# A change to a kernel

A Trainium2 kernel in raw Bass. Each change is traced through the code before it is run; then its result is given, and at the end why.

## The inputs

From the reference program:

~~~python
D_MODEL = 1024
BATCH = 1
SEQ = 1024
DEPTH = 2
CONV_WIDTH = D_MODEL // 2
CONV_HEADS = 8
CONV_K = 3
POOL_WIDTH = D_MODEL // 2
POOL_WINDOWS = (2, 4, 8, 16)
POOL_GROUPS = len(POOL_WINDOWS)
POOL_GROUP_DIM = POOL_WIDTH // POOL_GROUPS
MIX_WIDTH = CONV_WIDTH + POOL_WIDTH
IN_COLS = 4 * CONV_WIDTH + 2 * POOL_WIDTH
NORM_EPS = 1e-6
DEPTH_2 = 1
CHUNK = 64
Q_BLOCK = 128
GMLP_BLOCK = 128
A_GROUPS = 4
A_GDIM = 64
A_WIDTH = A_GROUPS * A_GDIM
B_HEADS = 4
B_QK_DIM = 64
B_V_DIM = 2 * B_QK_DIM
B_WIDTH = B_HEADS * B_V_DIM
C_HEADS = 4
C_HEAD_DIM = 64
C_WIDTH = C_HEADS * C_HEAD_DIM
IDX_HEADS = 8
IDX_DIM = 32
TOPK_MAX = 256
MIX_WIDTH_2 = A_WIDTH + B_WIDTH + C_WIDTH
FFN_HIDDEN = -(-8 * D_MODEL // (3 * 256)) * 256
OFF_A_U = 0
OFF_A_V = OFF_A_U + A_WIDTH
OFF_B_Q = OFF_A_V + A_WIDTH
OFF_B_K = OFF_B_Q + B_HEADS * 2 * B_QK_DIM
OFF_B_V = OFF_B_K + B_HEADS * 2 * B_QK_DIM
OFF_C_Q = OFF_B_V + B_WIDTH
OFF_C_K = OFF_C_Q + C_WIDTH
OFF_C_V = OFF_C_K + C_WIDTH
def setup_inputs(seed=0):
    out = dict(first_inputs(seed))
    for name, value in second_inputs(seed + 1).items():
        if name != "x":
            out[name + "_2"] = value
    return out
def setup_inputs(seed=0):
    import zlib
    import numpy as np
    out = dict(_drawn_inputs(seed))
    spreads = {}
    factors = {'gmlp_b_s_2': 3.404,
     'gmlp_ln_g_2': 7.49,
     'gmlp_ln_b_2': 37.571,
     'lam_q1_2': 4.993,
     'lam_k1_2': 3.666,
     'lam_k2_2': 3.278,
     'diff_subln_g_2': 5.303,
     'ln1_b_2': 2.675,
     'ln2_b_2': 2.84}
    for name, (base, spread) in spreads.items():
        noise = np.random.default_rng([zlib.crc32(name.encode()), seed]).standard_normal(out[name].shape)
        drawn = base * np.exp(spread * noise) if base else spread * noise
        out[name] = jnp.asarray(drawn.astype(out[name].dtype))
    for name, factor in factors.items():
        out[name] = (out[name] * factor).astype(out[name].dtype)
    return out
~~~

## The kernel

This version passes the check below. Parts that the changes do not touch are left out, as marked.

~~~python
import math
from contextlib import ExitStack, contextmanager
import concourse.bass as bass
from concourse import mybir
FP32 = mybir.dt.float32
FP32R = mybir.dt.float32r
INT32 = mybir.dt.int32
BF16 = mybir.dt.bfloat16
ALU = mybir.AluOpType
ACT = mybir.ActivationFunctionType
AX = mybir.AxisListType
P = 128
D = 1024
T = 1024
KT = D // P
TT = T // P
HALF = 512
LAYERS = 2
CW = D // 2
CB = CW // P
TAPS = 3
WINDOWS = (2, 4, 8, 16)
PAD = 8
# ... lines 24 to 94 left out
def bits_in_unit(n):
    at = sum(BITS_IN_V) + sum(k for n_, k in BITS_IN_UNIT.items() if n_ < n)
    return range(at, at + BITS_IN_UNIT.get(n, 0))
# ... lines 98 to 112 left out
        self.sem, self.base = sem, base
    def at(self, n):
        return self.sem, self.base + n
class Tally:
    def __init__(self, eng, sem, start=0):
        self.eng, self.sem, self.n, self.off = eng, sem, start, 0
# ... lines 119 to 138 left out
def build(nc, x, c, w_ada, b_ada, g_pre, w_in, w_conv, w_pool, pool_scale, w_out, g_post,
# ... lines 140 to 149 left out
    x_one = nc.dram_tensor("x_one", [P, KT, T], FP32).ap()
    w_ada_v = w_ada.rearrange("l (p t) n -> l p t n", t=KT)
    with ExitStack() as ctx:
# ... lines 153 to 172 left out
        mod = sb("mod", [P, LAYERS, 3 * KT])
        pre_gain = sb("pre_gain", [P, LAYERS, KT])
        post_gain = sb("post_gain", [P, LAYERS, KT])
# ... lines 176 to 192 left out
        with over() as t:
            xT = t("xT", [P, KT, T])
            yT = t("yT", [P, KT, T])
            u_buf = t("u_buf", [P, T])
            cu = t("cu", [P, TAPS - 1 + T])
            conv = t("conv", [P, T])
            gate_buf = t("gate_buf", [P, T])
            p_buf = t("p_buf", [P, PAD + T])
            win_a = t("win_a", [P, PAD + T])
            win_b = t("win_b", [P, PAD + T])
            gp_buf = t("gp_buf", [P, T])
            wpool_sb = t("wpool_sb", [P, LAYERS * len(WINDOWS), P])
# ... lines 205 to 207 left out
        with over() as t:
# ... lines 209 to 212 left out
            for n, w in enumerate((TAPS - 1 + T, T, T, PAD + T, PAD + T, PAD + T, T)):
# ... lines 214 to 299 left out
        late_piece, late_sum = [sq, sq_sum], sq_odd
        ada_sum, shift_sum = conv, u_buf
        scale_row, shift_row = cu[0:1, TAPS - 1:TAPS - 1 + T], p_buf[0:1, PAD:PAD + T]
        x_junk = [u_buf[:], gate_buf[:], gp_buf[:], sq[:], sq_odd[:], win_a[:, PAD:], win_b[:, PAD:], p_buf[:, PAD:]]
        bank = [ctx.enter_context(nc.psum_tensor(f"pair{i}", [P, T], FP32)) for i in range(4)]
# ... lines 305 to 324 left out
        o_copied, sq_ready, sq_added = sem("o_copied"), sem("sq_ready"), sem("sq_added")
# ... lines 326 to 329 left out
        late_used, late_col, late_taken = sem("late_used"), sem("late_col"), sem("late_taken")
# ... lines 331 to 339 left out
        ROW_G_PRE = ROW_B_ADA + LAYERS * 3 * KT
        ROW_G_POST = ROW_G_PRE + LAYERS * KT
        ROW_CONV = ROW_G_POST + LAYERS * KT
        ROW_PSCALE = ROW_CONV + LAYERS * TAPS * CB
        N_ROWS = ROW_PSCALE + LAYERS * CB
# ... lines 345 to 349 left out
        U_IDX = LAYERS * UL
# ... lines 351 to 360 left out
        SP_X, SP_MIX = 4 * LAYERS * KT, (4 * LAYERS + 2) * KT
# ... lines 362 to 383 left out
        x_stored, x_again = Again(c_loaded, 16), Again(lam_loaded, 16 * 4)
# ... lines 385 to 402 left out
        def half(a):
            return slice(a * HALF, (a + 1) * HALF)
        def x_square(k):
            return (u_buf, conv, gate_buf, cu[:, TAPS - 1:])[k // 2][:, half(k % 2)]
# ... lines 407 to 449 left out
        def p1_buf(p):
            return rstd2_diag[:, half(p % 2)]
        def down_weight(hi, a, n):
            if a < 2:
                return (early_hi if hi else early_lo)[:, a, 0:n]
            return (w_hi if hi else w_lo)[(U_DOWN + a) % 2][:, 0:n]
        def f_tile(hi, f):
            g = max(n for n in range(len(GROUPS)) if F_AT[n] <= f)
            k = f - F_AT[g]
            if g == 0:
                return (act_hi if hi else act_lo)[:, 2 * k:2 * k + 2, half(0)]
            a = ((f_hi, f_lo), (act_hi, act_lo))[1 - g % 2][0 if hi else 1]
            return a[:, k, :].rearrange("p (h t) -> p h t", h=2)
        def down_tiles(a):
            return GROUPS[a // KT]
        def u_blocks(l):
            return l * UL + P1_LOOP + 2
        def u_out(l):
            return u_blocks(l) + 2 * LP
        def last_of(l):
# ... lines 470 to 482 stand in the diff
        def b_slot(hi, g):
            n = SLOT_OF[g % BLOCKS]
            if n == 4:
                return (spare_hi if hi else spare_los[g // BLOCKS])[:]
            return (w_hi if hi else w_lo)[n // 2][:, KB * (n % 2):KB * (n % 2 + 1), :]
        def b_total(g):
            n, at = SLOT_OF[g % BLOCKS], KB * (1 - g // BLOCKS)
            return wpool_sb[:, at:at + KB, :] if n == 4 else w_total[:, KB * n:KB * (n + 1), :]
        def b_raw(row, part):
            return w_raw[row][:, KB * part:KB * (part + 1), :]
        def b_source(i):
            return ((0, 0), (1, 1), (0, 1))[i]
        def b_free(eng, p, i):
            g = MS * p + i
            n = g % BLOCKS
            if SLOT_BEFORE[n] is not None:
                eng.wait_ge(*b_done.at(g - n + SLOT_BEFORE[n] + 1))
            elif SLOT_OF[n] < 4:
                eng.wait_ge(unit_done, 2 + u_blocks(p // LP) - 1 + SLOT_OF[n] // 2)
        def b_landed(eng, p, row):
# ... lines 503 to 509 left out
        D_RAW = {d: d_halves(xT[:, 2 * n], xT[:, 2 * n + 1]) for n, d in enumerate((T4, T1, T2, T3))}
# ... lines 511 to 514 left out
        ROW1 = (cu[:, TAPS - 1:], p_buf[:, PAD:], gate_buf[:])
        ROW2 = (win_b[:, PAD:], gp_buf[:], cu[:, TAPS - 1:])
# ... lines 517 to 534 left out
        def _(sp):
# ... lines 536 to 550 left out
                sp.wait_ge(*b_lo.at(MS * p + 3))
            def load_blocks(p):
                for row, r in enumerate(PAIR_ROLES[kind_of(p)]):
                    l = p // LP
                    if p % LP:
                        blocks_used(p - 1)
                    else:
                        sp.wait_ge(hi_ready, 1 + u_blocks(l) + row)
                        sp.wait_ge(lo_ready, 1 + u_blocks(l) + row)
                    sp.dma_start(w_raw[row][:], w_in_of(l, turn_of(p) - CB * l, r)).then_inc(raw_loaded[row], 16)
            def load_late(l, m):
                s_, t = divmod(KT + m, KT)
                layer, third = divmod(ADA_EARLY + s_, 3)
                if m >= LATE_RING:
                    sp.wait_ge(late_used, KT + m - LATE_RING + 1)
                sp.wait_ge(y_conv, 1 + CB * (l + 1))
                sp.wait_ge(y_pool, 1 + CB * (l + 1))
                sp.dma_start(late_ring[m % LATE_RING], w_ada_v[layer, :, t, third * D:(third + 1) * D])\
                  .then_inc(late_ready(m)[0], 16)
            def load_out(l, n):
                if n < 2:
# ... lines 572 to 580 stand in the diff
                load(l * UL + P1_UNITS + n, n % 2, w_out_v[l, :, :, n % KT * P:(n % KT + 1) * P])
            for l in range(LAYERS):
                for q in range(P1_LOOP):
                    if l == 0 and q == 1:
                        for t in range(KT):
                            sp.wait_ge(x_tile[t], 16)
                            sp.dma_start(act_region[:, KT + t, :], w_ada_v[0, :, t, 0:D]).then_inc(shift_loaded[t], 16)
                    if l == 0 and q == 2:
                        sp.dma_start(wpool_sb[:, 0:CB, :], w_pool[0].rearrange("g c d -> c g d")).then_inc(small_loaded, 16)
                    load_in(l, l * UL + q, q % 2, 0, HALF_ORDER[q // P1_ROLES][q % P1_ROLES])
                for row, r in enumerate(PAIR_ROLES[0]):
                    load(u_blocks(l) - 2 + row, row, w_in_of(l, 1, r))
                for p in range(LP * l, LP * (l + 1)):
                    load_blocks(p)
                for n in range(2 * KT):
# ... lines 596 to 603 stand in the diff
                        sp.dma_start(vw_raw[:, 4 * s_:4 * s_ + 4, :],
                                     w_in_2v[:, 4 * s_:4 * s_ + 4, OFF_B_V:OFF_B_V + HALF]).then_inc(vw_loaded[s_], 16)
            sp.wait_ge(hi_ready, 1 + U_IDX)
            sp.wait_ge(lo_ready, 1 + U_IDX)
            sp.dma_start(w_raw[0][:, :, 0:IN_W - OFF_I_K], w_in_2v[:, :, OFF_I_K:IN_W])\
              .then_inc(raw_loaded[0], 16)
            load(U_IDX + 1, 1, w_in_2v[:, :, OFF_I_Q:OFF_I_Q + P])
            sp.wait_ge(x_even, KT // 2 * 2 * LAYERS)
            sp.wait_ge(x_odd, KT // 2 * 2 * LAYERS)
            sp.dma_start(x_mid[:, :, half(1)], xT[:, :, half(1)]).then_inc(x_kept, 16)
            load(U_IDX + 2, 0, w_in_2v[:, :, OFF_I_Q + P:OFF_I_K])
            def unit_load(n):
                u = U_PROJ + n
                sp.wait_ge(hi_ready, 1 + u)
                if n < 2:
                    sp.wait_ge(lo_ready, 1 + u)
                else:
                    sp.wait_ge(pool_lo, n - 1)
                src = w_in_2v[:, :, UNIT_COLS[n]:UNIT_COLS[n] + P] if n < N_UNITS else \
                    w_out_2v[:, :, (n - N_UNITS) % KT * P:((n - N_UNITS) % KT + 1) * P]
                sp.dma_start(w_raw[u % 2][:], src).then_inc(raw_loaded[u % 2], 16)
# ... lines 625 to 732 left out
        def _(pool):
# ... lines 734 to 740 left out
            own.did(g.memset(cu[:, 0:TAPS - 1], 0.0))
            for b in (p_buf, win_a, win_b):
                own.did(g.memset(b[:, 0:PAD], 0.0))
# ... lines 744 to 766 left out
                    .then_inc(late_loaded[n % 2], 16)
            pool.wait_ge(late_used, KT)
            def y_sum(l, a, ks):
                for k in ks:
                    pool.wait_ge(sq_ready, (2 * l + a) * KT + k + 1)
                    if k == 0:
                        pool.wait_ge(rstd_spread, 2 if l == 0 else 6)
                        i = g.tensor_copy(sq_sum[:, half(a)], sqs[0][:, half(a)])
                    else:
                        pool.wait_ge(sq_added, (2 * l + a) * (KT - 1) + k)
                        i = g.tensor_tensor(sq_sum[:, half(a)], sq_sum[:, half(a)], sqs[k % 2][:, half(a)], ALU.add)
                    i.then_inc(sq_added, 1)
            def x_odds(l, a, ks):
                for k in ks:
                    pool.wait_ge(y_scaled, (2 * l + a) * (KT // 2) + k // 2 + 1)
                    g.tensor_tensor(xT[:, k, half(a)], xT[:, k, half(a)], yT[:, k, half(a)], ALU.add).then_inc(x_odd, 1)
            for l in range(LAYERS):
                for n in range(KT - 2):
                    pool.wait_ge(s_hi, (4 * l + 2) * KT + n + 1)
                    k = Y_ORDER[n]
                    g.tensor_tensor(act_lo[:, k, half(0)], yT[:, k, half(0)], f32(act_hi[:, k, half(0)]), ALU.subtract)\
# ... lines 788 to 800 stand in the diff
                pool.wait_ge(hi_ready, 1 + u + 2)
                g.tensor_tensor(w_lo[u % 2][:], w_raw[u % 2][:], f32(w_hi[u % 2][:]), ALU.subtract)\
                    .then_inc(pool_lo, 1)
            for n in range(2):
                unit_lo(n)
            for s_ in range(2):
                pool.wait_ge(vw_hi_done, 3 + s_)
                g.tensor_tensor(vw_lo[:, 4 * s_:4 * s_ + 4, :], vw_raw[:, 4 * s_:4 * s_ + 4, :],
                                f32(vw_hi[:, 4 * s_:4 * s_ + 4, :]), ALU.subtract).then_inc(vw_lo_done, 1)
                unit_lo(2 + s_)
            pool.wait_ge(score_added, 4 * len(ROUNDS))
            g.iota(dist_bias[:], pattern=[[-1, T]], base=T - P, channel_multiplier=1,
                   allow_small_or_imprecise_dtypes=True).then_inc(dist_iota, 1)
            unit_lo(4)
            pool.wait_ge(dist_signed, 2)
            g.memset(dist_bias[0:CHUNK, T - CHUNK:T], MASKED).then_inc(dist_ready, 1)
            for n in range(5, N_UNITS):
                unit_lo(n)
            pool.wait_ge(c_taken, TT - 1)
            for n in range(N_UNITS, N_UNITS + 2):
# ... lines 821 to 842 left out
        def _(act):
# ... lines 844 to 892 left out
            def x_squares(a, ks):
                for k in ks:
                    x_updated(0, a, k)
                    A(x_square(k), xT[:, k, half(a)], ACT.Square).then_inc(xsq_ready, 1)
            def x_hi(a, ks):
                for k in ks:
                    x_updated(1, a, k)
                    A(act_hi[:, k, half(a)], xT[:, k, half(a)], ACT.Copy).then_inc(s_hi, 1)
# ... lines 901 to 908 left out
            def role(l, j, r, split=False):
                n = CB * l + j
                if r == 0:
                    act.wait_ge(c_used, 1 + n)
                    A(u_buf[:], bank[0][:], ACT.Copy).then_inc(u_copied, 1)
                if r == 3:
                    act.wait_ge(y_conv, 1 + n)
                    A(gate_buf[:], bank[3][:], ACT.Silu).then_inc(gate_done, 1)
                if r == 4:
# ... lines 918 to 921 left out
                    if split:
                        A(p_buf[:, PAD + HALF:], bank[0][:, half(1)], ACT.Copy).then_inc(p_copied, 1)
                    else:
                        A(p_buf[:, PAD:], bank[0][:], ACT.Copy).then_inc(p_copied, 1)
                if r == 5:
                    act.wait_ge(y_pool, 1 + n)
                    if split:
                        act.wait_ge(gp_half, 2 * l + 1)
                        A(gp_buf[:, half(0)], gp_buf[:, half(0)], ACT.Silu).then_inc(gp_half, 1)
                        A(gp_buf[:, half(1)], bank[1][:, half(1)], ACT.Silu).then_inc(gp_done, 1)
                    else:
                        A(gp_buf[:], bank[1][:], ACT.Silu).then_inc(gp_done, 1)
            def p_first(l):
                act.wait_ge(unit_done, 2 + l * UL + 1)
                act.wait_ge(pooled, 1 + CB * l)
                A(p_buf[:, PAD:PAD + HALF], bank[0][:, half(1)], ACT.Copy).then_inc(p_half, 1)
            def gp_first(l):
                act.wait_ge(unit_done, 2 + l * UL + 2)
                act.wait_ge(y_pool, 1 + CB * l)
                A(gp_buf[:, half(0)], bank[1][:, half(1)], ACT.Copy).then_inc(gp_half, 1)
            def diff_round(l, d, k):
# ... lines 943 to 951 left out
                b = {T2: mod[:, l, KB + k:KB + k + 1], T3: ln_b_diff[:, k:k + 1]}.get(d)
# ... lines 953 to 997 left out
            def gate_half(p):
                act.wait_ge(*row1_made.at(p + 1))
                A(gate_buf[:, half(1)], gate_buf[:, half(1)], ACT.Silu).then_inc(gate_done, 1)
            def gp_silu(p):
                act.wait_ge(*row2a_made.at(p + 1))
                act.wait_ge(*row2b_made.at(p + 1))
                A(gp_buf[:], gp_buf[:], ACT.Silu).then_inc(gp_done, 1)
# ... lines 1005 to 1058 left out
                        b_round(p + 1, 3)
                y1_hi(l, KT - 2)
                out1_hi(l, 1)
                y1_hi(l, KT - 1)
            for r, row in enumerate((scale_row, shift_row)):
                act.wait_ge(row_summed, r + 1)
                A(row, bank[(3, 1)[r]][0:1, :], ACT.Copy).then_inc(row_copied, 1)
                act.wait_ge(raw_loaded[r], 16)
                A(w_hi[r][:], w_raw[r][:], ACT.Copy).then_inc(hi_ready, 1)
                if r == 0:
                    act.wait_ge(par_ready, 2)
                    A(lam[:], lam[:], ACT.Exp).then_inc(lam_exp, 1)
            act.wait_ge(mod_ready, 1)
            in_hi(0, 0, range(KT))
            for l in range(LAYERS):
                base, out0 = l * UL, l * UL + P1_UNITS
                for q in range(P1_ROLES):
                    hi_at(base + q + 2)
                    if q == 0:
                        p_first(l)
                    if q == 1:
# ... lines 1080 to 1088 stand in the diff
                        x_squares(1, range(4 * (q - 1), 4 * q))
                    if l and q == 2:
                        act.dma_start(x_one[:, :, half(1)], xT[:, :, half(1)]).then_inc(x_stored.sem, 16)
                    if l and q == 3:
                        root(4, 1)
                    if l and q == 4:
                        in_hi(1, 1, range(3))
                    if l and q == 5:
                        in_hi(1, 1, range(3, KT))
                act.wait_ge(small_loaded, 16 * (l + 1))
                for q, r in enumerate(HALF_ORDER[1]):
                    hi_at(base + P1_ROLES + q + 2)
                    role(l, 0, r, split=True)
                block_turns(l)
                own.did(A(table[:], ones[:, 0:1], ACT.Sqrt))
                for d in range(KT):
                    hi_at(out0 + d + 2)
                    o_taken(l, 0, d)
                    if d < 2:
                        y_hi(l, 1, range(4 * d, 4 * d + 4))
                for d in range(KT):
# ... lines 1110 to 1115 left out
                    if l == 0 and d == 2:
                        act.dma_start(x_one[:, :, half(0)], xT[:, :, half(0)]).then_inc(x_stored.sem, 16)
# ... lines 1118 to 1123 left out
                    if l and d == 2:
                        act.dma_start(x_mid[:, :, half(0)], xT[:, :, half(0)]).then_inc(x_kept, 16)
# ... lines 1126 to 1469 left out
        def _(dve):
            v = nc.vector
            own = Tally(dve, dve_own)
            for s_ in (c_used, y_conv, pooled, y_pool, f_mul, late_taken):
                dve.sem_inc(s_, 1)
            dve.sem_inc(lo_ready, 2)
            for t in range(TT):
                dve.wait_ge(xT_done, t + 1)
                v.tensor_copy(xT[:, :, t * P:(t + 1) * P], bank[1 + t % 2][:].rearrange("p (k c) -> p k c", c=P))\
# ... lines 1479 to 1536 left out
            def pre(l):
                own.did(v.scalar_tensor_tensor(pre_gain[:, l], mod[:, l, KT:2 * KT], 1.0,
                                               params[:, ROW_G_PRE + l * KT:ROW_G_PRE + (l + 1) * KT],
                                               ALU.add, ALU.mult))
            def post(l):
                own.did(v.tensor_tensor(post_gain[:, l], mod[:, l, 2 * KT:3 * KT],
                                        params[:, ROW_G_POST + l * KT:ROW_G_POST + (l + 1) * KT], ALU.mult))
            pre(0)
            def late_pieces(j, ts):
                for t in ts:
                    dve.wait_ge(late_loaded[t % 2], j * (8 * KT) + 16 * (t // 2 + 1))
                    ada_add(late_sum, late_piece[t % 2][:], t, late_used)
                    dve.wait_ge(late_used, j * KT + t + 1)
            def late_add(m):
                s_, t = divmod(KT + m, KT)
                dve.wait_ge(*late_ready(m))
                ada_add(late_sums[s_], late_ring[m % LATE_RING], t, late_used)
                dve.wait_ge(late_used, KT + m + 1)
            def late_take(s_):
                dve.wait_ge(late_col, s_ + 2)
                at = (ADA_EARLY + s_) * KT
                v.tensor_tensor(mod_all[:, at:at + KT], late_columns[s_], params[:, ROW_B_ADA + at:ROW_B_ADA + at + KT],
                                ALU.add).then_inc(late_taken, 1)
                dve.wait_ge(late_taken, s_ + 2)
# ... lines 1561 to 1569 left out
            def in_scale(l, a, ks):
                dve.wait_ge(rstd_spread, 1 + a if l == 0 else (4, 6)[a])
                for k in ks:
                    v.scalar_tensor_tensor(yT[:, k, half(a)], xT[:, k, half(a)], pre_gain[:, l, k:k + 1],
# ... lines 1574 to 1584 left out
            def y_normed(l, a, ks):
                dve.wait_ge(rstd_spread, 2 + ((1, 3), (5, 6))[l][a])
                dve.wait_ge(o_copied, (2 * l + a + 1) * KT)
                for k in ks:
# ... lines 1589 to 1592 left out
                    else:
                        own.did(i)
                        v.tensor_tensor(xT[:, k, half(a)], xT[:, k, half(a)], yT[:, k, half(a)], ALU.add)\
                            .then_inc(x_even, 1)
            def x_lo(a, ks):
                for k in ks:
                    dve.wait_ge(s_hi, SP_X + a * KT + k + 1)
                    v.tensor_tensor(act_lo[:, k, half(a)], xT[:, k, half(a)], f32(act_hi[:, k, half(a)]), ALU.subtract)\
                        .then_inc(s_lo, 1)
            def role(l, j, r, between=None, step=None):
# ... lines 1603 to 1605 left out
                if r == 1 and step != 1:
                    dve.wait_ge(u_copied, n + 1)
                    v.tensor_tensor(cu[:, TAPS - 1:], bank[1][:], u_buf[:], ALU.mult).then_inc(c_used, 1)
                if r == 1 and step != 0:
                    dve.wait_ge(c_used, 1 + n + 1)
                    tap = ROW_CONV + l * TAPS * CB
                    own.did(v.tensor_scalar(conv[:], cu[:, 0:T], col(tap), None, ALU.mult))
                    for k in range(1, TAPS):
                        own.did(v.scalar_tensor_tensor(conv[:], cu[:, k:k + T], col(tap + k * CB), conv[:],
                                                       ALU.mult, ALU.add))
                if r == 2:
                    v.tensor_tensor(conv[:], bank[2][:], conv[:], ALU.mult).then_inc(b_used, 1)
                    dve.wait_ge(b_used, n + 1)
                if r == 3:
                    dve.wait_ge(gate_done, 1 + n + 1)
                    v.tensor_tensor(yT[:, bass.ds(j, 1), :].rearrange("p a t -> p (a t)"), conv[:], gate_buf[:],
                                    ALU.mult).then_inc(y_conv, 1)
                if r == 4:
                    dve.wait_ge(p_copied, 1 + n + 1)
                    own.did(v.tensor_tensor(win_a[:, PAD:], p_buf[:, PAD:], p_buf[:, PAD - 1:PAD - 1 + T], ALU.add))
                    src, dst = win_a, win_b
                    for k in range(len(WINDOWS) - 1):
                        s = 2 << k
                        own.did(v.scalar_tensor_tensor(dst[:, PAD:], src[:, PAD - s:PAD - s + T],
                                                       win_on[:, k, bass.ds(j, 1)], src[:, PAD:],
                                                       ALU.mult, ALU.add))
                        src, dst = dst, src
                        if between and k == 1:
                            between()
                    own.did(v.tensor_tensor(src[:, PAD:PAD + 16], src[:, PAD:PAD + 16],
                                            win_fix[:, bass.ds(j, 1), :].rearrange("p a t -> p (a t)"), ALU.mult))
                    v.scalar_tensor_tensor(win_a[:, PAD:], src[:, PAD:], win_inv[:, bass.ds(j, 1)], p_buf[:, PAD:],
                                           ALU.mult, ALU.subtract).then_inc(pooled, 1)
                    dve.wait_ge(pooled, 1 + n + 1)
                if r == 5:
                    dve.wait_ge(gp_done, 1 + n + 1)
                    dve.wait_ge(mixed, 1 + n + 1)
                    v.scalar_tensor_tensor(yT[:, bass.ds(CB + j, 1), :].rearrange("p a t -> p (a t)"), bank[2][:],
                                           col(ROW_PSCALE + l * CB), gp_buf[:], ALU.mult, ALU.mult)\
                        .then_inc(y_pool, 1)
                    if l == 0:
# ... lines 1647 to 1653 stand in the diff
                v.tensor_tensor(D_RAW[T2][k], y11, D_RAW[T1][k], ALU.subtract).then_inc(y_diff.sem, 1)
                dve.wait_ge(*y_diff.at(4 * (KB * l + k) + 2))
                v.tensor_tensor(D_RAW[T4][k], y10, D_RAW[T2][k], ALU.subtract).then_inc(y_diff.sem, 1)
                v.tensor_tensor(D_RAW[T3][k], y11, y01, ALU.subtract).then_inc(y_diff.sem, 1)
            def diff_low(l, d, k):
                dve.wait_ge(*y_diff_hi.at(d_count(l, d, k)))
                b = {T2: mod[:, l, KB + k:KB + k + 1], T3: ln_b_diff[:, k:k + 1]}.get(d)
                o, hi = D_LO[d][k], f32(D_HI[d][k])
                if b is None:
                    i = v.tensor_tensor(o, D_RAW[d][k], hi, ALU.subtract)
                else:
                    i = v.scalar_tensor_tensor(o, D_RAW[d][k], b, hi, ALU.add, ALU.subtract)
                i.then_inc(y_diff_lo.sem, 1)
            def b_sum(p, n):
                g = MS * p + 3 + n
                b_free(dve, p, 3 + n)
                if n:
                    dve.wait_ge(*b_summed.at(4 * p + n))
                else:
                    b_landed(dve, p, 0)
                    b_landed(dve, p, 1)
# ... lines 1675 to 1703 left out
            def stage(p, step):
                n, j, l, kind = turn_of(p), turn_of(p) % CB, p // LP, kind_of(p)
                if kind == 0:
                    tap = ROW_CONV + l * TAPS * CB + j
                    if step == 0:
# ... lines 1709 to 1711 left out
                        v.tensor_tensor(cu[:, TAPS - 1:], win_b[:, PAD:], cu[:, TAPS - 1:], ALU.mult).then_inc(c_used, 1)
                        dve.wait_ge(c_used, 1 + n + 1)
                        own.did(v.tensor_scalar(conv[:], cu[:, 0:T], params[:, tap:tap + 1], None, ALU.mult))
                    if step == 1:
                        for k in range(1, TAPS):
                            own.did(v.scalar_tensor_tensor(conv[:], cu[:, k:k + T], params[:, tap + k * CB:tap + k * CB + 1],
                                                           conv[:], ALU.mult, ALU.add))
                if kind == 1:
                    if step == 0:
                        dve.wait_ge(*row1_kept.at(p + 1))
                        dve.wait_ge(*row1_made.at(p + 1))
                        own.did(v.tensor_tensor(win_a[:, PAD:], p_buf[:, PAD:], p_buf[:, PAD - 1:PAD - 1 + T], ALU.add))
                    src, dst = ((win_a, win_b), (win_b, win_a))[step % 2]
                    for k in ((0,), (1, 2), ())[step]:
                        s = 2 << k
                        own.did(v.scalar_tensor_tensor(dst[:, PAD:], src[:, PAD - s:PAD - s + T],
                                                       win_on[:, k, j:j + 1], src[:, PAD:], ALU.mult, ALU.add))
                        src, dst = dst, src
                    if step == 2:
                        own.did(v.tensor_tensor(win_b[:, PAD:PAD + 16], win_b[:, PAD:PAD + 16], win_fix[:, j, :], ALU.mult))
                        v.scalar_tensor_tensor(win_a[:, PAD:], win_b[:, PAD:], win_inv[:, j:j + 1], p_buf[:, PAD:],
                                               ALU.mult, ALU.subtract).then_inc(pooled, 1)
                        dve.wait_ge(pooled, 1 + n + 1)
                if kind == 2:
                    if step == 0:
                        dve.wait_ge(*row2a_made.at(p + 1))
                        v.tensor_tensor(conv[:], cu[:, TAPS - 1:], conv[:], ALU.mult).then_inc(b_used, 1)
                    if step == 1:
                        dve.wait_ge(b_used, n + 1)
                        dve.wait_ge(gate_done, 1 + n + 1)
                        v.tensor_tensor(yT[:, j, :], conv[:], gate_buf[:], ALU.mult).then_inc(y_conv, 1)
# ... lines 1743 to 1747 left out
            def pool_out(p):
# ... lines 1749 to 1752 left out
                v.scalar_tensor_tensor(yT[:, CB + j, :], mix_bank(p)[:], params[:, at:at + 1], gp_buf[:],
# ... lines 1754 to 1818 left out
            lo_at(0)
            dve.wait_ge(ada_col, 2)
            own.did(v.tensor_tensor(mod_all[:, 0:KT], shift_cols, params[:, ROW_B_ADA:ROW_B_ADA + KT], ALU.add))
            dve.wait_ge(ada_col, 3)
            v.tensor_tensor(mod_all[:, 0:KT], mod_all[:, 0:KT], shift_row_cols, ALU.add).then_inc(mod_ready, 1)
            dve.wait_ge(mod_ready, 1)
            in_lo(0, 0, range(4))
            lo_at(1)
            in_lo(0, 0, range(4, KT))
            for l in range(LAYERS):
                base, out0 = l * UL, l * UL + P1_UNITS
                if l == 0:
                    for q in range(P1_ROLES):
                        lo_at(base + q + 2)
                        if q == 0:
                            in_scale(0, 1, range(KT))
                        if q in (1, 2):
                            in_lo(0, 1, range(4 * (q - 1), 4 * q))
                        if q >= 3:
                            late_pieces(0, range(2 * (q - 3), 2 * (q - 2)))
# ... lines 1839 to 1844 stand in the diff
                    lo_at(base + 4)
                    y_normed(0, 1, range(6, KT))
                    lo_at(base + 5)
                    rooted(4, 1)
                    in_scale(1, 1, range(2))
                    for k in range(2, KT):
                        in_lo(1, 1, range(k - 2, k - 1))
                        in_scale(1, 1, range(k, k + 1))
                        if k == 2:
                            lo_at(base + 6)
                        if k == 4:
                            lo_at(base + 7)
                    in_lo(1, 1, range(KT - 2, KT))
                dve.wait_ge(s_lo, (4 * l + 2) * KT)
                own.did(v.tensor_tensor(ln_b_diff[:], mod[:, l, KB:KT], mod[:, l, 0:KB], ALU.subtract))
                for q, r in enumerate((4, None, 1, 2, 3, 5)):
                    if l == 0 or q != 1:
                        lo_at(base + P1_ROLES + q + 2)
                    if r == 3:
                        y_diffs(l, 0)
                        dve.wait_ge(*y_diff.at(4 * KB * l + 4))
                    if r == 5:
                        y_diffs(l, 1)
                    role(l, 0, r, (lambda: lo_at(base + P1_ROLES + 3)) if l and q == 0 else None)
                    if l == 0 and r is None:
                        late_pieces(0, range(6, KT))
                block_turns(l)
                if l == 0:
# ... lines 1873 to 1905 stand in the diff
                            in_lo(1, 0, range(4))
                        if d == 6:
                            in_lo(1, 0, range(4, KT))
                    else:
                        if d in (2, 3):
                            x_lo(0, range(4 * (d - 2), 4 * (d - 1)))
                        if d in (5, 6):
                            s_ = d - 5
                            dve.wait_ge(vw_hi_done, 1 + s_)
# ... lines 1915 to 1920 stand in the diff
                    x_lo(1, range(k - 2, k - 1))
            x_lo(1, range(KT - 2, KT))
            dve.wait_ge(lam_exp, 1)
            own.did(v.tensor_tensor(lam[:, 0:1], lam[:, 1:2], lam[:, 0:1], ALU.subtract))
            own.did(v.tensor_scalar(lam[:, 0:1], lam[:, 0:1], LAM_INIT, None, ALU.subtract))
            own.did(v.tensor_scalar(sub_gain[:], params2[:, ROW2_SUB:N_ROWS2], 1.0 - LAM_INIT, None, ALU.mult))
            own.did(v.memset(bit_val[:], 1))
            own.did(v.tensor_tensor(bit_val[:, 0:BITS], bit_val[:, 0:BITS], bit_no[:, 0:BITS],
                                    ALU.logical_shift_left))
            lo_next(U_IDX, 0, 2, 0)
            dve.wait_ge(iwT_done, 1)
            v.tensor_scalar(index_w[:], bank[3][:, 0:TT * 64].rearrange("p (t c) -> p t c", c=64)[:, :, ID:ID + IH],
                            (IH * ID) ** -0.5, None, ALU.mult).then_inc(iw_ready, 1)
            dve.wait_ge(iw_ready, 1)
            m = 0
            for n, (i, a, w, hh) in enumerate(ROUNDS):
                sc = score[:, sel_at(i) + a:sel_at(i) + a + w]
                for g in range(4):
                    dve.wait_ge(relu_done, m + 1)
                    h = 4 * hh + g
# ... lines 1941 to 2464 left out
        def _(pe):
# ... lines 2466 to 2600 left out
                    if 2 < k < kt - 1:
                        row(1, k - 3)
                for k in range(kt - 4, kt):
                    row(1, k)
            def split_at(n, k, low):
                if low:
                    pe.wait_ge(s_lo, n + k + 1)
                else:
                    pe.wait_ge(s_hi, n + k + 1)
            def mixing(l, j):
                n = CB * l + j
                pe.wait_ge(pooled, 1 + n + 1)
                pe.wait_ge(b_used, n + 1)
                pe.wait_ge(wpool_ready, n + 1)
                for h in range(2):
                    i = mm(bank[2][:, h * HALF:(h + 1) * HALF], wpool_now,
                           win_a[:, PAD + h * HALF:PAD + (h + 1) * HALF], start=True, stop=True)
                i.then_inc(mixed, 1)
                if l == 0:
                    pe.wait_ge(late_used, (j + 1) * KT)
# ... lines 2621 to 2626 stand in the diff
                token_cols(sqs[1], bank[3], a, False, True).then_inc(stat_done, 1)
            def late_row(s_):
                pe.wait_ge(late_used, (s_ + 1) * KT)
                columns(late_sums[s_], late_columns[s_]).then_inc(late_col, 1)
            def x_stat(a, k0):
                for k in (k0, k0 + 1):
                    pe.wait_ge(xsq_ready, a * KT + k + 1)
                    for t in range(TT // 2):
                        i = mm(bank[3][:, a * HALF + t:a * HALF + t + 1], x_square(k)[:, t * P:(t + 1) * P], ones[:, 0:1],
                               start=k == 0 and t == 0, stop=k == KT - 1 and t == TT // 2 - 1)
                if k == KT - 1:
                    i.then_inc(stat_done, 1)
            def in_product(p, i):
                g = MS * p + i
                pe.wait_ge(*b_hi.at(g + 1))
                pe.wait_ge(*b_lo.at(g + 1))
                l = p // LP
                first = 1 + CB * l + 1
                if p % LP == 0:
                    if i == 0:
                        pe.wait_ge(y_pool, first)
                    if i == 1:
                        pe.wait_ge(gate_done, first)
                        pe.wait_ge(late_taken, 2)
# ... lines 2651 to 2685 left out
            def block_mixing(p):
# ... lines 2687 to 2689 left out
                for h in range(2):
                    i_ = mm(mix_bank(p)[:, half(h)], wpool_now, win_a[:, PAD + h * HALF:PAD + (h + 1) * HALF],
# ... lines 2692 to 2730 left out
            for l in range(LAYERS):
# ... lines 2732 to 2758 left out
                                      second=lambda: pe.wait_ge(gp_half, 2 * l + 1))
                        continue
                    if r == 4:
                        pe.wait_ge(p_half, l + 1)
                    if r == 1:
                        pe.wait_ge(gp_half, 2 * l + 1)
                    if r == 0:
                        pe.wait_ge(p_copied, 1 + CB * l + 1)
                    if r == 5:
                        pe.wait_ge(c_used, 1 + CB * l + 1)
                    half_product(base + P1_ROLES + q, r % SPLIT, 1,
                                 (lambda k, low: split_at((4 * l + 1) * KT, k, low)) if q == 0 else None)
                mixing(l, 0)
                block_turns(l)
                pe.wait_ge(p_copied, 1 + CB * l + CB)
                for d in range(KT):
                    if d == 1:
                        pe.wait_ge(gp_done, 1 + CB * l + CB)
                    if d >= 2:
                        pe.wait_ge(o_copied, 2 * l * KT + d - 1)
                    if d < 2:
# ... lines 2780 to 2793 stand in the diff
                    chain_spread = None
                    if d == 1:
                        chain_spread = lambda: spread(0, 3 if l == 0 else 7)
                    if l == 0 and d in (3, 4):
                        chain_spread = (lambda: x_stat(0, 2)) if d == 3 else (lambda: x_stat(0, 6))
# ... lines 2799 to 2806 stand in the diff
                        spread(0, 4)
            def v_chunk(n, between=(), middle=None):
                g, t = divmod(n, TT)
                o = bank[g][:, half(t % 2)]
                if n < 2:
                    pe.wait_ge(o_copied, 4 * KT - 1)
                else:
                    pe.wait_ge(vc_copied, n - 1 if n <= TT + 1 else TT + 2 * (n - 1 - TT))
                for k in range(KT):
                    if n == 0:
                        split_at(SP_X, k, False)
                    if t == 0 and k % 4 == 0:
                        pe.wait_ge(vw_hi_done, 2 * g + k // 4 + 1)
                        pe.wait_ge(vw_lo_done, 2 * g + k // 4 + 1)
                    if middle and k == KT // 2:
                        middle()
                    for c_, (x_, w) in enumerate(((act_hi, vw_hi), (act_hi, vw_lo), (act_lo, vw_hi))):
                        if n == 0 and c_ == 2:
                            split_at(SP_X, k, True)
                        i_ = mm(o, x_[:, k, t * P:(t + 1) * P], w[:, k, :], start=(k == 0 and c_ == 0),
                                stop=(k == KT - 1 and c_ == 2))
# ... lines 2828 to 2868 left out
            pe.wait_ge(y_scaled, 2 * LAYERS * (KT // 2))
# ... lines 2870 to 3173 left out
~~~

## The check

Each version is built for the chip and then run in the instruction-level simulator with its race detector on. The run must end, and the outputs must be finite and agree with the reference within bounds. A version can fail by a data race, a semaphore race, a deadlock, NaN or inf, wrong values, a read of memory that it has not written, or a refusal by the build. The simulator fills memory that was never written with NaN and refuses most reads of bytes that still belong to an earlier tile. The race detector takes semaphore waits and drains, with what follows from them, as order. Queue order serves between TensorE's matmuls and transposes, except in the row-tile case below; on another engine it does not order a compute instruction's write after an earlier compute instruction's read, whatever the distance. It also counts as data races, when nothing orders them, two engines on one PSUM bank and 32-partition quadrant, reads included; two matmuls from different row tiles of one tiling mode into one bank and quadrant; and two Pool instructions in which different Q7 cores both read or both write the same 16 partitions, the cores being counted from each operand's start partition. A wait on an engine's compute instruction covers its earlier compute instructions. Most reads of SBUF or PSUM bytes last written under another tensor's name are refused, padding included.

## Change 1, to the kernel above

~~~diff
--- before.py
+++ after.py
@@ -470,13 +470,13 @@
             return LP * (l + 1) - 1
         LATE = 3 * KT
         LATE_RING = 6
-        LATE_AT = ({1: (0,), 2: (1, 2, 3), 3: (4, 5, 6), 4: (7, 8, 9), 5: (10, 11, 12), 6: (13, 14, 15)},
-                   {d: (15 + d,) if d < KT - 1 else (22, 23) for d in range(1, KT)})
-        LATE_LOAD = ({3: (0, 1, 2, 3), 5: (4, 5, 6), 6: (7, 8, 9), 7: (10, 11, 12), 8: (13, 14, 15)},
-                     {3: (16, 17), 4: (18, 19), 5: (20,), 6: (21,), 7: (22,), 8: (23,)})
-        late_ring = [win_a[:, PAD:], win_b[:, PAD:], p_buf[:, PAD:], u_buf[:], conv[:], gate_buf[:]]
-        late_sums = [late_sum, gp_buf, cu[:, TAPS - 1:], gp_buf]
-        late_columns = [bank[3][:, 0:KT], bank[3][:, 0:KT], bank[2][:, 0:KT], bank[3][:, 0:KT]]
+        LATE_AT = ({1: (0, 1), 2: (2, 3), 3: (4, 5), 4: (6, 7), 5: (8, 9), 6: (10, 11), 7: (12, 13), KT + 2: (14, 15)},
+                   {1: (16, 17), 2: (18,), 3: (19, 20), 4: (21,), 5: (22, 23)})
+        LATE_LOAD = ({2: (0, 1), 3: (2, 3), 4: (4, 5), 6: (6, 7), 7: (8, 9), 8: (10, 11), 9: (12, 13), 10: (14, 15)},
+                     {3: (16, 17), 4: (18, 19), 5: (20, 21), 6: (22,), 7: (23,)})
+        late_ring = [conv[:], gate_buf[:], win_a[:, PAD:], win_b[:, PAD:], p_buf[:, PAD:], u_buf[:]]
+        late_sums = [late_sum, cu[:, TAPS - 1:], gp_buf, gp_buf]
+        late_columns = [bank[3][:, a * HALF:a * HALF + KT] for a in (0, 0, 1, 1)]
         def late_ready(m):
             return x_tile[m % LATE_RING], 16 * (3 + m // LATE_RING)
         Y_ORDER = (0, 1, 2, 4, 5, 6, 7, 3)
@@ -572,9 +572,10 @@
                     blocks_used(last_of(l))
                     sp.dma_start(w_raw[n][:], w_out_v[l, :, :, n * P:(n + 1) * P]).then_inc(raw_loaded[n], 16)
                     return
-                if n == 2:
+                if n in (KT, KT + 3):
+                    a = half(n // (KT + 1))
                     sp.wait_ge(*b_done.at(MS * last_of(l) + 5))
-                    sp.dma_start(xT[:], x_one).then_inc(x_again.sem, 16)
+                    sp.dma_start(xT[:, :, a], x_one[:, :, a]).then_inc(x_again.sem, 16)
                 if l == 0 and n == KT:
                     sp.wait_ge(*b_done.at(BLOCKS))
                     sp.dma_start(wpool_sb[:, CB:, :], w_pool[1].rearrange("g c d -> c g d")).then_inc(small_loaded, 16)
@@ -596,8 +597,8 @@
                     load_out(l, n)
                     for m in LATE_LOAD[l].get(n, ()):
                         load_late(l, m)
-                    if l == LAYERS - 1 and n in (KT + 1, KT + 3):
-                        s_ = (n - KT - 1) // 2
+                    if l == LAYERS - 1 and n in (KT + 2, KT + 3):
+                        s_ = n - KT - 2
                         sp.wait_ge(late_col, 5)
                         sp.wait_ge(y_conv, 1 + CB * LAYERS)
                         sp.wait_ge(y_pool, 1 + CB * LAYERS)
@@ -788,13 +789,14 @@
                      .then_inc(s_lo, 1)
                 y_sum(l, 0, range(KT - 1))
                 y_sum(l, 1, range(1))
-                pool.wait_ge(*x_again.at(16 * (l + 1)))
+                pool.wait_ge(*x_again.at(16 * (2 * l + 1)))
                 x_odds(l, 0, (1,))
                 y_sum(l, 1, range(1, 2))
                 x_odds(l, 0, (3, 5))
                 y_sum(l, 1, range(2, 3))
                 x_odds(l, 0, (7,))
                 y_sum(l, 1, range(3, KT - 1))
+                pool.wait_ge(*x_again.at(16 * (2 * l + 2)))
                 x_odds(l, 1, range(1, KT, 2))
             def unit_lo(n):
                 u = U_PROJ + n
@@ -1080,9 +1082,9 @@
                         gp_first(l)
                     if l == 0 and q in (1, 2):
                         in_hi(0, 1, range(4 * (q - 1), 4 * q))
-                    if l == 0 and q == 3:
+                    if l == 0 and q < KT // 2:
                         act.wait_ge(xT_ready, TT)
-                        act.dma_start(x_one, xT[:]).then_inc(x_stored.sem, 16)
+                        act.dma_start(x_one[:, 2 * q:2 * q + 2, :], xT[:, 2 * q:2 * q + 2, :]).then_inc(x_stored.sem, 16)
                     if l and q == 0:
                         root(3, 1)
                     if l and q in (1, 2):
@@ -1647,7 +1649,7 @@
                         late_take(0)
             def y_diffs(l, k):
                 if k == 0:
-                    dve.wait_ge(*x_stored.at((16, 48)[l]))
+                    dve.wait_ge(*x_stored.at((64, 96)[l]))
                 y00, y01, y10, y11 = (yT[:, KB * n + k, half(a)] for n in range(2) for a in range(2))
                 v.tensor_tensor(D_RAW[T1][k], y01, y00, ALU.subtract).then_inc(y_diff.sem, 1)
                 dve.wait_ge(*y_diff.at(4 * (KB * l + k) + 1))
@@ -1839,6 +1841,7 @@
                 else:
                     lo_at(base + 2)
                     rooted(3, 1)
+                    dve.wait_ge(*x_again.at(32))
                     y_normed(0, 1, range(2))
                     lo_at(base + 3)
                     y_normed(0, 1, range(2, 6))
@@ -1873,33 +1876,34 @@
                     dve.wait_ge(late_taken, 2)
                     post(0)
                 for d in range(KT):
+                    if l == 0 and d == KT - 1:
+                        late_take(1)
                     lo_at(out0 + d + 2)
                     if d < 2:
                         y_lo(l, 1, range(4 * d, 4 * d + 4))
                     for m in LATE_AT[l].get(d, ()):
                         late_add(m)
-                    if l == 0 and d == KT - 1:
-                        late_take(1)
                 for d in range(KT):
+                    if l and d == 0:
+                        late_take(3)
+                        post(1)
                     lo_at(out0 + KT + d + 2)
                     if d == 0:
-                        late_take(2 + l)
-                        if l == 0:
-                            pre(1)
-                        else:
-                            post(1)
-                    if d == 0:
                         rooted(1 if l == 0 else 5, 0)
-                        dve.wait_ge(*x_again.at(16 * (l + 1)))
+                        dve.wait_ge(*x_again.at(16 * (2 * l + 1)))
                         y_normed(l, 0, range(2))
                     if d == 1:
                         y_normed(l, 0, range(2, 6))
                     if d == 2:
                         y_normed(l, 0, range(6, KT))
+                    for m in LATE_AT[l].get(KT + d, ()):
+                        late_add(m)
                     if l == 0:
                         if d == 3:
                             rooted(2, 0)
                         if d == 4:
+                            late_take(2)
+                            pre(1)
                             in_scale(1, 0, range(6))
                         if d == 5:
                             in_scale(1, 0, range(6, KT))
@@ -1915,6 +1919,7 @@
                             v.tensor_tensor(vw_lo[:, 4 * s_:4 * s_ + 4, :], vw_raw[:, 4 * s_:4 * s_ + 4, :],
                                             f32(vw_hi[:, 4 * s_:4 * s_ + 4, :]), ALU.subtract).then_inc(vw_lo_done, 1)
             rooted(6, 1)
+            dve.wait_ge(*x_again.at(64))
             for k in range(KT):
                 y_normed(1, 1, range(k, k + 1))
                 if k >= 2:
@@ -2621,6 +2626,8 @@
                     pe.wait_ge(gate_done, 1 + n + 1)
                     columns(late_sum, bank[3]).then_inc(late_col, 1)
             def y_stat(l, a, chain):
+                if a:
+                    pe.wait_ge(late_taken, 4 + l)
                 pe.wait_ge(sq_added, (2 * l + a + 1) * (KT - 1))
                 token_cols(sq_sum, bank[3], a, True, False)
                 pe.wait_ge(sq_ready, (2 * l + a + 1) * KT)
@@ -2780,14 +2787,13 @@
                         if d == 1:
                             out1_pair(l)
                         continue
-                    if l == 0 and d == KT - 1:
+                    if l == 0 and d == KT - 2:
                         late_row(1)
                     half_product(out0 + d, d % 2, 0, (lambda k, low: split_at((4 * l + 2) * KT, k, low)) if d == 0 else None)
                 pe.wait_ge(y_pool, 1 + CB * l + CB)
                 pe.wait_ge(gate_done, 1 + CB * l + CB)
-                if l == 0:
-                    pe.wait_ge(late_taken, 3)
-                late_row(2 + l)
+                if l:
+                    late_row(3)
                 for d in range(KT):
                     if d >= 2:
                         pe.wait_ge(o_copied, (2 * l + 1) * KT + d - 1)
@@ -2799,8 +2805,10 @@
                     half_product(out0 + KT + d, d % 2, 1, (lambda k, low: split_at((4 * l + 3) * KT, k, low)) if d == 0 else None,
                                  between=chain_spread)
                     if d == 0:
-                        pe.wait_ge(late_taken, 4 + l)
+                        pe.wait_ge(late_taken, 3)
                         y_stat(l, 0, 1)
+                    if l == 0 and d == 3:
+                        late_row(2)
                     if l == 0 and d in (2, 3):
                         x_stat(0, 4 * (d - 2))
                     if l == 0 and d == 4:
~~~

### Trace

1. Diff in order.
 - `LATE_AT`/`LATE_LOAD`: new turns for pieces 0 to 23. `late_ring` is reordered, `late_sums[1..3]` become cu, gp_buf, gp_buf, and `late_columns` are now all in bank[3], halves 0, 0, 1, 1.
 - `load_out`: x_again becomes two half DMAs per layer, at n=8 and n=11.
 - vw loads: n=9, 11 become n=10, 11.
 - Pool: x_again waits become 16·(2l+1) and 16·(2l+2).
 - ACT: the x_one store becomes four DMAs at q=0..3. `y_diffs` waits 64/96.
 - DVE: x_again waits 32 and 64 are added, and `late_take` calls move.
 - PE: `y_stat` waits late_taken for a=1, and `late_row` calls move.

2. Ring feed, layer 0. Pieces 0,1 load at n=2 and are used at d=1. Pieces 6,7 load at n=6 and wait late_used 9 and 10, which come from pieces 0,1 at d=1. They are used at d=4, after `lo_at(out0+6)`. Pieces 12,13 load at n=9, wait for 6,7 (d=4), and are used at d=7 after `lo_at(out0+9)`. Pieces 14,15 load at n=10, wait for 8,9 (d=5), and are used at second-loop d=2. No cycle appears.

3. Layer 1. Piece 16 uses slot 4 and 17 slot 5, loaded at n=3. With `LATE_AT` d=1, `lo_at(out0+3)` needs the n=3 unit load and the pieces follow it. Pieces 22,23 load at n=6 and 7, wait for 16 and 17, and are used at d=5 after unit 7. This closes.

4. Are sums clobbered? s_=1 (pieces 0..7) accumulates in cu, and `late_row(1)` at PE d=6 waits late_used 16, reached at d=4. `x_square(6)` overwrites cu only after xT updates, which DVE makes after `late_take(1)` has waited late_col 3. s_=2 sits in gp_buf until `late_row(2)` after PE d=3; DVE `late_take(2)` at d=4 waits late_col 4. s_=3 reuses gp_buf in layer 1, later than that. Closed.

5. Do conv, gate_buf and u_buf as ring slots meet `x_squares`? Their last layer-0 pieces are 12, 13 and 11, read by DVE by d=7. The squares wait on x_even/x_odd, which descend from later DVE work. Closed by `x_updated`'s producers, though that helper's body is left out.

6. PSUM. bank[3] is [P, 1024] fp32, so its halves are two 2 KiB banks. Half 0: `late_row(1)`, then `y_stat(l,0)` behind `pe.wait_ge(late_taken, 3)`, which `late_take(1)` supplies. Half 1: `late_row(2)`, then `y_stat(0,1)` behind late_taken 4; `late_row(3)`, then `y_stat(1,1)` behind 5. `x_stat(0, ...)` writes half 0 only. No overlap of columns with statistics remains.

7. Deadlock on the takes? `late_take(1)` precedes `lo_at(out0+9)`; PE's `late_row(1)` precedes unit 6, whose weights are already low-split. `late_take(3)` precedes `lo_at(out0+10)`; `late_row(3)` needs units up to 7 and late_used 32, reached at d=5. `late_row(2)` needs late_used 24 from DVE second-loop d=2, while DVE's `lo_at(out0+14)` needs unit 12, after `late_row(2)`. No cycle. `pre(1)` follows `late_take(2)` and precedes `in_scale(1,0)`.

8. x_stored: four DMAs give 64, plus half 0 (80), plus half 1 (96). The printed waits take the whole totals, 64 and 96, so in-flight sharing is harmless there: every increment is required.

9. x_one contents. The layer-0 store of half 0 at ACT d=2 follows xT updates that followed x_again 16; the SP read of half 1 is a disjoint region. Half 1 is rewritten in layer 1 after DVE's wait for 32. The addresses close, provided each x_again wait means what it says.

10. x_again totals: layer 0 issues DMA A (half 0, n=8) and DMA B (half 1, n=11), each +16 on the one semaphore. DVE waits `x_again.at(16)` at second-loop d=0, and Pool waits 16 before `x_odds(0, 0, (1,))`. Can B's increments reach the semaphore before A has finished? That asks what SP waits for between A and B.

11. SP between A and B: `load` for n=8, 9, 10 (body left out, but `unit_load` shows the pattern `hi_ready, 1 + u`, meaning unit u-2 is split), pieces 10..15 with late_used up to KT+10 (DVE d=5), and `b_done` again. Unit 10's load needs unit 8's split, done at DVE first-loop d=6. B is issued before the load for n=11. DVE's wait for x_again 16 stands after `lo_at(out0+10)`, in the second loop. No printed SP wait descends from it, so B can be issued while A is in flight.

12. Does the queue order them? The Trainium skill's DMA page says completion is not FIFO per issuing engine, and that two in-flight DMAs sharing one semaphore let a wait for the earlier total pass on the later one's engine completions. So 16 can be reached with part of A missing, and xT half 0 is then updated from bytes not landed.

13. Is the sharing closed elsewhere? Single raw_loaded, x_tile and late_loaded waits are each separated by consumer counts such as `late_used, KT + m - LATE_RING + 1`. x_again has none between A and B. Layer 1 repeats it: C at n=8 and D at n=11, waited at 48. Between them the vw load at n=10 waits late_col 5, which comes from PE's `late_row(3)`, before DVE's x_again 48. Still no order. The previous version had one x_again DMA per layer, and layer 0's wait preceded layer 1's DMA.

14. C after B across layers is fine: `dve.wait_ge(*x_again.at(32))` in layer 1 precedes the blocks whose b_done gates C. Only the intermediate totals 16 and 48 are ambiguous.

15. Weighing: ring, sums, PSUM halves and takes close on printed lines. The open place is the wait for 16 (first) and 48, which increments of two unordered DMAs can meet. It does not depend on values or on a cycle, so the likely first report is a semaphore race; the same looseness would otherwise show as a data race on xT half 0. Some doubt remains because the body of `load` is left out.

Verdict before the run: it fails with a semaphore race (chance of passing: 30 in 100).

### Result

The version passed the check. It also gave the right result on a Trainium2 chip.

## Why change 1 passed

A near version failed with a data race:

~~~text
PsumBankConflict: PSUM bank conflict (core 0): PE WRITE(pair3) and the earlier DVE READ(pair3) both use PSUM bank 6, partitions 0-31, and nothing orders them: the earlier instruction is DVE instruction #330 and engine PE is only synchronized with DVE instructions through #327.
Prior Instruction I-5393 : DVE TensorTensor wait:S[late_col]>=3 out=[dt.float32@mod_set+24:[[48, 128], [1, 8]]] in=[dt.float32@pair3_set:[[1024, 128], [1, 8]], dt.float32@params_wpool_set+24:[[256, 128], [1, 8]]] op=AluOpType.add  update:S[late_taken]++1
[cut]
~~~

From that version to this one:

~~~diff
--- before.py
+++ after.py
@@ -475,6 +475,6 @@
         LATE_LOAD = ({2: (0, 1), 3: (2, 3), 4: (4, 5), 6: (6, 7), 7: (8, 9), 8: (10, 11), 9: (12, 13), 10: (14, 15)},
                      {3: (16, 17), 4: (18, 19), 5: (20, 21), 6: (22,), 7: (23,)})
-        late_ring = [win_a[:, PAD:], win_b[:, PAD:], p_buf[:, PAD:], u_buf[:], conv[:], gate_buf[:]]
-        late_sums = [late_sum, gp_buf, cu[:, TAPS - 1:], gp_buf]
+        late_ring = [conv[:], gate_buf[:], win_a[:, PAD:], win_b[:, PAD:], p_buf[:, PAD:], u_buf[:]]
+        late_sums = [late_sum, cu[:, TAPS - 1:], gp_buf, gp_buf]
         late_columns = [bank[3][:, a * HALF:a * HALF + KT] for a in (0, 0, 1, 1)]
         def late_ready(m):
@@ -2627,4 +2627,6 @@
                     columns(late_sum, bank[3]).then_inc(late_col, 1)
             def y_stat(l, a, chain):
+                if a:
+                    pe.wait_ge(late_taken, 4 + l)
                 pe.wait_ge(sq_added, (2 * l + a + 1) * (KT - 1))
                 token_cols(sq_sum, bank[3], a, True, False)
@@ -2804,4 +2806,5 @@
                                  between=chain_spread)
                     if d == 0:
+                        pe.wait_ge(late_taken, 3)
                         y_stat(l, 0, 1)
                     if l == 0 and d == 3:
~~~

The tightest place is `bank[3]`, half 0. `late_row(1)` leaves its columns there, DVE reads them in `late_take(1)`, and PE then writes statistics into the same bank.

`late_taken` starts at 1, so `late_take(0)` makes it 2 and `late_take(1)` makes it 3. `pe.wait_ge(late_taken, 3)` before `y_stat(l, 0, 1)` therefore orders the read before the write.

The near version lacks that line. The ring and sum lines also differ, but they add no order between PE and this read. The message names a DVE read with `S[late_col]>=3` and output `mod_set+24`, which is `late_take(1)`. The PE write in bank 6 is likely `token_cols` of `y_stat(0, 0, 1)`. The message supplies the rule: two engines on one bank and quadrant need an order. The PSUM page says such overlap is also a hardware error. Half 1 is guarded by `late_taken, 4 + l`.

The shared `x_again` likely holds through the unit loads. Each half DMA is followed on the SP queue by a 128-partition load. By the DMA page, a semaphore increment lands only after every earlier write from that SDMA engine, so a full `raw_loaded` covers the half DMA too. ACT raises `hi_ready` after that. The load for n=10, if `load` waits as `unit_load` does, then holds SP before the second half DMA.

The trace in hindsight. Steps 11 to 13 went wrong. Step 11 says "No printed SP wait descends from it, so B can be issued while A is in flight". It looked only for a wait descending from DVE's `x_again` wait, though A's landing itself would suffice. It had already noted that unit 10's load needs unit 8's split. That split waits for a load queued behind A, with 128 partitions and so all 16 engines.

Step 12 states the page's rule on a shared semaphore correctly, but that rule is for two DMAs in flight together. Its "So 16 can be reached with part of A missing" rests on step 11 and falls with it, as does step 15's open place at 16 and 48. The strongly ordered increment on the same page, with `unit_load`'s `sp.wait_ge(hi_ready, 1 + u)`, would have shown the order.

Step 13's "x_again has none between A and B" and step 14's "Only the intermediate totals 16 and 48 are ambiguous" fall with it; layer 1 has the same chain at n=8 to n=11. Step 6 closed the PSUM risk correctly, and its counts 3, 4 and 5 recount.

To carry over. When DMAs share a semaphore with intermediate waits, check whether a later DMA on the same queue, using all 16 engines, is awaited before the next increment is issued. When a take, or the wait that guards it, moves around a PSUM bank that TensorE writes again, find the wait that orders the read before the next write.
